# A change to a kernel

A Trainium2 kernel in raw Bass. Each change is traced through the code before it is run; then its result is given, and at the end why.

## The inputs

From the reference program:

~~~python
D_MODEL = 1024
BATCH = 1
SEQ = 1024
DEPTH = 2
GRID_W = 64
CTX_LEN = 256
EPS = 1e-6
POOL_GROUPS = 4
POOL_WINDOWS = (2, 4, 8, 16)
POOL_WIDTH = D_MODEL // 4
POOL_GROUP_DIM = POOL_WIDTH // POOL_GROUPS
HEAD_DIM = 128
N_Q_HEADS = (D_MODEL - POOL_WIDTH) // HEAD_DIM
N_KV_HEADS = 2
ATT_WIDTH = N_Q_HEADS * HEAD_DIM
KV_WIDTH = N_KV_HEADS * HEAD_DIM
Q_BLOCK = 128
ROPE_THETA = 10000.0
ROPE_FREQS = HEAD_DIM // 4
EVEN_SPLITS = (POOL_WIDTH, 2 * POOL_WIDTH, 2 * POOL_WIDTH + ATT_WIDTH,
               2 * POOL_WIDTH + ATT_WIDTH + KV_WIDTH, 2 * POOL_WIDTH + ATT_WIDTH + 2 * KV_WIDTH)
EVEN_IN = 2 * POOL_WIDTH + 2 * ATT_WIDTH + 2 * KV_WIDTH
EVEN_MIX = POOL_WIDTH + ATT_WIDTH
HY_ORDER = 2
HY_WIDTH = 3 * D_MODEL // 4
HY_EMB = 33
HY_BANDS = (HY_EMB - 1) // 2
HY_HIDDEN = 64
HY_DECAY_TARGET = 1e-2
HY_FAST_DECAY = 0.3
HY_SLOW_DECAY = 1.5
FN_WIDTH = D_MODEL - HY_WIDTH
ODD_IN = (HY_ORDER + 2) * HY_WIDTH + 2 * FN_WIDTH
ODD_MIX = HY_WIDTH + FN_WIDTH
def setup_inputs(seed=0):
    out = dict(first_inputs(seed))
    for name, value in second_inputs(seed + 1).items():
        if name != "x":
            out[name + "_2"] = value
    return out
def setup_inputs(seed=0):
    import zlib
    import numpy as np
    out = dict(_drawn_inputs(seed))
    spreads = {}
    factors = {'ctx': 8.0,
     'c_ctx': 5.512,
     'b_mod': 5.807,
     'norm_g': 2.7,
     'pool_scale': 5.599,
     'q_norm_g': 8.0,
     'k_norm_g': 8.0,
     'hy_conv_b': 8.0,
     'hy_b1': 7.104,
     'hy_b2': 5.239,
     'hy_freq': 8.0,
     'ssm_a_re_2': 200.0,
     'ssm_a_im_2': 28.344,
     'ssm_log_dt_2': 30.288,
     'ssm_b_re_2': 39.384,
     'ssm_b_im_2': 39.648,
     'ssm_c_re_2': 39.376,
     'ssm_c_im_2': 39.736}
    for name, (base, spread) in spreads.items():
        noise = np.random.default_rng([zlib.crc32(name.encode()), seed]).standard_normal(out[name].shape)
        drawn = base * np.exp(spread * noise) if base else spread * noise
        out[name] = jnp.asarray(drawn.astype(out[name].dtype))
    for name, factor in factors.items():
        out[name] = (out[name] * factor).astype(out[name].dtype)
    return out
~~~

## The kernel

This version passes the check below. Parts that the changes do not touch are left out, as marked.

~~~python
from contextlib import ExitStack
import numpy as np
import concourse.bass as bass
from concourse import mybir
F32 = mybir.dt.float32
F32R = mybir.dt.float32r
BF16 = mybir.dt.bfloat16
ALU = mybir.AluOpType
ACT = mybir.ActivationFunctionType
AX_X = mybir.AxisListType.X
P = 128
D = 1024
T = 1024
H = 512
KB = D // P
CTX = 256
# ... lines 17 to 22 left out
RING = 4
# ... lines 24 to 30 left out
        self.name, self.t0, self.tiles, self.n0, self.dram = name, t0, tiles, n0, dram
def plan():
    stages, t, n, dram = {}, 0, 0, 0
    for name, tiles, outs in (
        ("mod", 24, 0),
        ("ev_in", 24, 24),
        ("ev_out", 32, 8),
        ("fn_in", 4, 4),
        ("od_in", 24, 24),
# ... lines 40 to 52 left out
    ):
        if name.endswith("b"):
            stages[name] = Linear(name, t, tiles, n, stages[name[:-1] + "a"].dram)
        else:
            stages[name] = Linear(name, t, tiles, n, dram)
            dram += tiles
        t += tiles
        n += outs
    return stages
PLAN = plan()
# ... lines 63 to 69 stand in the diff
    pe = act = dve = pool = also = None
def span(base, it, step):
    return it * step + base if step else base
def build(nc, ins, out, stop=None):
    ctx = ExitStack()
    with ctx:
        _build(nc, ctx, ins, out, stop)
def _build(nc, ctx, ins, out, stop):
    def sb(name, words):
        return ctx.enter_context(nc.sbuf_tensor(name, [P, words], F32))
    def sem(name):
        return ctx.enter_context(nc.semaphore(name))
    XT_ = sb("resid", KB * T)
    WR = sb("w_ring", RING * TILE)
    with ExitStack() as first_use:
        HT_ = first_use.enter_context(nc.sbuf_tensor("hidden", [P, KB * T], F32))
        AR = first_use.enter_context(nc.sbuf_tensor("arena", [P, 29184], F32))
# ... lines 87 to 100 left out
    RINV = sb("rinv", T)
    SQ = sb("squares", 2 * H)
    IDENT = sb("ident", P)
    ONES = sb("ones", P)
    VEC = sb("vectors", N_VECS)
    MOD = sb("mods", 96)
    PS = ctx.enter_context(nc.psum_tensor("banks", [P, 8, H], F32))
    def ar(at, words, pattern=None, **kw):
        v = AR[:, at:at + words]
        return v.rearrange(pattern, **kw) if pattern else v
    def three(t, blocks, width):
        return t[:, 0:blocks * width].rearrange("p (k t) -> p k t", k=blocks)
    XT, HT = three(XT_, KB, T), three(HT_, KB, T)
    W = WR[:, :].rearrange("p (s k n) -> p s k n", s=RING, k=KB)
    def vec(name, i=0, n=1):
        c = VECS[name][0] + i
        return VEC[:, c:c + n]
# ... lines 118 to 120 left out
    w_done = [sem(f"w_done{s}") for s in range(RING)]
# ... lines 122 to 136 left out
    def slot(st, j):
        return (st.t0 + j) % RING
    def loads(st, j):
        return (st.t0 + j) // RING + 1
    def wait_tile(eng, st, j, it=None, tiles=0):
        eng.wait_ge(w_full[slot(st, j)], span(16 * loads(st, j), it, 16 * tiles // RING) if it is not None
                    else 16 * loads(st, j))
    def wait_sums(eng, st, j, it=None, tiles=0):
        eng.wait_ge(w_done[slot(st, j)], span(loads(st, j), it, tiles // RING) if it is not None
                    else loads(st, j))
    def wait_pair(eng, st, n, it=None, outs=0):
# ... lines 148 to 157 left out
    def pairs_done(st, outs):
        return [(evicted[p], (st.n0 + outs + 1 - p) // 2) for p in range(2)]
    G0 = PLAN["glu"].t0
    w_hi, w_lo = sem("w_hi"), sem("w_lo")
    def round_ahead(a, st, j, it=None, tiles=0):
# ... lines 163 to 168 left out
    def split_tile(p, st, j, bank, srcs, at, width, it=None, tiles=0, ks=range(KB), first=True, last=True,
# ... lines 170 to 180 left out
        mm.then_inc(w_done[slot(st, j)], 1)
    def matmul_tile(pe, st, j, n, src, it=None, tiles=0, outs=0, width=T, between=None):
        wait_tile(pe, st, j, it, tiles)
        wait_pair(pe, st, n, it, outs)
        s, b = slot(st, j), 2 * pair(st, n)
        for k in range(KB):
# ... lines 187 to 190 left out
            if between is not None:
                between(k)
        mm.then_inc(w_done[s], 1)
    S = []
    n_sem = {key: sem("n_" + key) for key in ("sq_ready", "sq_free", "stat", "mean_in", "centred", "root",
                                              "scaled", "shifted")}
# ... lines 197 to 203 stand in the diff
        segs = [(i, min(H, tokens - i)) for i in range(0, tokens, H)]
        layer = kind == "layer"
        uses = {"sq_ready": KB, "sq_free": KB, "stat": layer, "mean_in": layer, "centred": KB * layer,
                "root": 1, "scaled": KB, "shifted": KB * (shift is not None)}
# ... lines 208 to 211 left out
        class St(Stage):
            between = None
        NORMS[name] = St
        St.done = [(n_sem[key], n_count[key]) for key in ("shifted", "root", "scaled") if uses[key]]
# ... lines 216 to 222 left out
        def pe(pe_):
            wait_done(pe_, first)
            if layer:
                for k in range(summed, KB):
                    mean_block(k)
            for i, (a, w) in enumerate(segs):
                for k in range(KB):
                    j = i * KB + k
                    wait(pe_, "sq_ready", j + 1)
# ... lines 232 to 237 stand in the diff
            nc.scalar.activation(rinv[:, a:a + w], PS[:, 6 + i, 0:w], ACT.Sqrt, scale=1.0 / D,
                                 bias=EPS(eps)).then_inc(n_sem["root"], 1)
        def act_stats(a_, link):
            wait_done(a_, first)
            if layer:
                for i, (a, w) in enumerate(segs):
                    wait(a_, "mean_in", i + 1)
                    nc.scalar.activation(AR[:, scratch + a:scratch + a + w], PS[:, 4 + i, 0:w], ACT.Identity,
                                         scale=1.0 / D).then_inc(n_sem["stat"], 1)
# ... lines 247 to 252 stand in the diff
                        wait(a_, "sq_free", j - 1)
                    nc.scalar.activation(SQ[:, (j % 2) * H:(j % 2) * H + w], src[:, k, a:a + w],
                                         ACT.Square).then_inc(n_sem["sq_ready"], 1)
                    if j == KB + 1:
                        root(a_, 0)
            if len(segs) == 1:
                root(a_, 0)
        def act_shift(a_, link):
            if early is not None:
                wait_done(a_, after)
            for i, (a, w) in enumerate(segs):
                if shift is not None:
                    for k in range(KB):
                        wait(a_, "scaled", i * KB + k + 1)
                        nc.scalar.activation(dst[:, k, a:a + w], dst[:, k, a:a + w], ACT.Identity,
                                             bias=shift(k)).then_inc(n_sem["shifted"], 1)
        def dve(v_, link):
            wait_done(v_, after)
# ... lines 271 to 277 left out
            for i, (a, w) in enumerate(segs):
# ... lines 279 to 283 left out
                if i == 0 and St.between is not None:
                    St.between(v_, wait)
# ... lines 286 to 307 left out
        S.append(St)
        return St.done
    EPSV = sb("eps", 2)
    def EPS(e):
        return EPSV[:, 0:1] if e == RMS_EPS else EPSV[:, 1:2]
    vec_in, x_in, ctx_in, tab_in = sem("vec_in"), sem("x_in"), sem("ctx_in"), sem("tab_in")
    consts = sem("consts")
    cond_ready, mod_ready, mod_done = sem("cond_ready"), sem("mod_ready"), sem("mod_done")
    A_AV, A_AG, A_Q, A_K, A_BG, A_V = 0, 2080, 4128, 10272, 12832, 18976
    A_S0 = 21536
    CT = ar(A_Q, KB * CTX, "p (k t) -> p k t", k=KB)
    COS, SIN = ar(A_S0, T), ar(A_S0 + T, T)
    QN, RT = A_S0 + 2 * T, A_S0 + 2 * T + 2 * H
    CTN = ar(A_S0 + 2 * T + 4 * H, KB * CTX, "p (k t) -> p k t", k=KB)
    INVCNT = ar(A_BG, 2 * T, "p (b t) -> p b t", b=2)
# ... lines 323 to 328 stand in the diff
        done = [(mod_done, 2)]
# ... lines 330 to 397 stand in the diff
    EV = ([("val", 0), ("val", 1), ("gate", 0), ("gate", 1), ("k", 0), ("k", 1), ("kctx", 0), ("kctx", 1),
           ("v", 0), ("v", 1), ("vctx", 0), ("vctx", 1)] + [("q", i) for i in range(6)]
          + [("bgate", i) for i in range(6)])
    SEGS = []
    for _j, (_kind, _i) in enumerate(EV):
# ... lines 403 to 413 left out
    def head_dst(kind, i, h, w):
        if kind == "q":
            return Q0[:, i * T + h * H:i * T + h * H + w]
        if kind == "k":
            return K0[:, i, CTX + h * H:CTX + h * H + w]
        return K0[:, i, 0:CTX]
# ... lines 420 to 434 stand in the diff
                    if g >= 2:
# ... lines 436 to 446 left out
            for j, (kind, i) in enumerate(EV):
# ... lines 448 to 461 left out
                else:
                    matmul_tile(p, st, j, j, src, width=width,
                                between=lambda k: heads(j) if k == 1 else None)
            assert all(not segs_of(j) for j in range(len(EV) - 2, len(EV)))
        def act(a, link):
            st = EvIn.st
            wait_done(a, EvIn.after)
            for j in range(len(EV)):
# ... lines 470 to 495 left out
                for g, _, h, w, _r in segs_of(j):
# ... lines 497 to 499 left out
                    nc.scalar.activation(RINV[:, (g % 2) * H:(g % 2) * H + w], PS[:, 4 + g % 2, 0:w], ACT.Sqrt,
# ... lines 501 to 507 stand in the diff
                    kind, i = EV[j - 1]
# ... lines 509 to 512 left out
                    gain = vec("q_g" if kind == "q" else "k_g")
# ... lines 514 to 516 left out
                    dst = AR[:, QN + (r % 2) * H:QN + (r % 2) * H + w] if rotated else head_dst(kind, i, h, w)
# ... lines 518 to 522 left out
                for g, r, h, w, rotated in segs_of(j - 2):
                    if rotated:
# ... lines 525 to 529 left out
                        nc.vector.tensor_tensor(rt, PS[:, 6 + r % 2, 0:w], SIN[:, h * H:h * H + w],
# ... lines 531 to 533 left out
                        dst = head_dst(kind, i, h, w)
                        nc.vector.tensor_tensor(dst, dst, rt, ALU.add).then_inc(e_head, 1)
# ... lines 536 to 542 stand in the diff
                g_.wait_ge(evicted[pair(st, b)], (st.n0 + b) // 2 + 1)
                x = AV[:, b, :]
                link(tt(pa[:, 1:1040], x[:, 0:1039], x[:, 1:1040], ALU.add))
                link(tt(pb[:, 2:1039], pa[:, 1:1038], pa[:, 3:1040], ALU.add))
                if b == 1:
                    link(tt(pa[:, 4:1037], pb[:, 2:1035], pb[:, 6:1039], ALU.add))
                    link(tt(pb[:, 8:1032], pa[:, 4:1028], pa[:, 12:1036], ALU.add))
                for lo, s in ((0, pa), (64, pb)):
                    m = s[lo:lo + 64, 8:8 + T]
                    link(tt(m, m, INVCNT[lo:lo + 64, b, :], ALU.mult))
                    y = x[lo:lo + 64, 8:8 + T]
                    i_ = tt(y, m, y, ALU.subtract)
                    link(i_)
                nc.gpsimd.memset(FLAG[:, 1:2], 0.0).then_inc(pool_mix, 1)
            for g, (j, h, w, rotated) in enumerate(SEGS):
                if not rotated:
                    continue
                r = sum(s[3] for s in SEGS[:g])
                kind, i = EV[j]
                g_.wait_ge(e_qn, g + 1)
                nc.gpsimd.tensor_tensor(head_dst(kind, i, h, w), AR[:, QN + (r % 2) * H:QN + (r % 2) * H + w],
                                        COS[:, h * H:h * H + w], ALU.mult).then_inc(e_cos, 1)
# ... lines 565 to 569 left out
    a_qc, a_s, a_mx, a_neg, a_p, a_rs = (sem("a_" + x) for x in ("qc", "s", "mx", "neg", "p", "rs"))
    a_pn, a_t, a_pta, a_ptb, a_pv, a_o = (sem("a_" + x) for x in ("pn", "t", "pta", "ptb", "pv", "o"))
# ... lines 572 to 576 left out
    class Attention(Stage):
        name = "attention"
        after = EvIn.done
        done = [(a_o, UNITS), (pme, 4)]
        def cycles(eng, fn, link=None, per=0):
# ... lines 582 to 595 left out
            run(20, 28, False)
            run(28, 44, True)
# ... lines 598 to 605 stand in the diff
                        p.wait_ge(pme, h + 1)
                    nc.tensor.matmul(PS[:, 6 + h, :], POOLW_T[:, b, :], AV[:, b, 8 + h * H:8 + h * H + H],
                                     start=True, stop=True).then_inc(pm, 1)
            p.wait_ge(pme, 4)
            def scores(it, u):
                par, kv = u % 2, kv_of(u)
                p.wait_ge(a_qc, span(u + 1, it, 2) if it is not None else u + 1)
                if u >= 2:
                    p.wait_ge(a_pta, span(u - 1, it, 2) if it is not None else u - 1)
                    p.wait_ge(a_ptb, span(u - 1, it, 2) if it is not None else u - 1)
# ... lines 616 to 674 left out
        def dve(v, link):
# ... lines 676 to 702 left out
            def cycle(it, i):
# ... lines 704 to 713 left out
                if i >= 1:
                    q = (i - 1) % 2
                    v.wait_ge(a_pv, v_(i))
                    at = span((i - 1) * P, it, 2 * P) if it is not None else (i - 1) * P
                    nc.vector.tensor_tensor(HT_[:, bass.ds(at + 2 * T, P)], PS[:, 6 + q, 0:P],
                                            BG[:, bass.ds(at, P)], ALU.mult).then_inc(a_o, 1)
# ... lines 720 to 727 left out
        def pool(g, link):
            wait_done(g, Attention.after)
            def copy(it, u):
                v_ = lambda n: span(n, it, 2) if it is not None else n
                if u >= 2:
                    g.wait_ge(a_s, v_(u - 1))
                at = span(u * P, it, 2 * P) if it is not None else u * P
                nc.gpsimd.tensor_copy(AR[:, A_QC + (u % 2) * P:A_QC + (u % 2 + 1) * P],
                                      Q0[:, bass.ds(at, P)]).then_inc(a_qc, 1)
            copy(None, 0)
            copy(None, 1)
            with g.Fori(0, UNITS // 2 - 1) as it:
                copy(it, 2)
                copy(it, 3)
    S.append(Attention)
# ... lines 743 to 768 stand in the diff
            for n in range(8):
                wait_sums(v, st, 4 * n + 3)
                nc.vector.scalar_tensor_tensor(XT[:, n, :], bank2(pair(st, n)), mod(0, 2, n), XT[:, n, :],
# ... lines 772 to 778 stand in the diff
    spilled, unspilled = sem("spilled"), sem("unspilled")
    ev_out_done = done
    h1_done = norm_stage("n_x1", "rms", XT, HT, T, RMS_EPS, lambda k: mod(1, 1, k), lambda k: mod(1, 0, k),
                         ev_out_done, rinv=ar(12800, T))
    B_Z, B_X1, B_X2, B_K, B_Y, B_TMP = 0, 2048, 4096, 6144, 10240, 14336
    B_COLS, B_INVN, B_TAB = 16386, 16397, 16896
    COLS = ar(B_COLS, 11)
# ... lines 786 to 792 stand in the diff
    XO = [ar(B_X1, 2048, "p (b c) -> p b c", b=8), ar(B_X2, 2048, "p (b c) -> p b c", b=8)]
    M1 = XT
    C1 = float(np.float32(6.28125))
    C2 = float(np.float32(TWO_PI - 6.28125))
# ... lines 797 to 805 left out
    mlp_in, hp_mm, hp_arg, hp_sin = sem("mlp_in"), sem("hp_mm"), sem("hp_arg"), sem("hp_sin")
# ... lines 807 to 809 left out
    ANG, ROT_N = AR[0:64, E0 + T + 128:E0 + 2 * T + 128], AR[0:64, E0 + 2 * T + 128:E0 + 3 * T + 128]
    HDN1 = AR[0:64, E0 + 3 * T + 128:E0 + 4 * T + 128]
    class HyPrep(Stage):
        name = "hy_prep"
        done = [(hp_sin, 2)] + h1_done
        def pool(g, link):
            wait_done(g, Attention.done)
            g.dma_start(EMB, ins["hy_emb"]).then_inc(mlp_in, 16)
            g.dma_start(W1, ins["hy_w1"]).then_inc(mlp_in, 16)
            g.dma_start(W2, ins["hy_w2"]).then_inc(mlp_in, 16)
            g.dma_start(COLS, ins["hy_cols"]).then_inc(dft_in, 16)
            g.dma_start(ar(0, 8192, "p (i b t) -> p i b t", i=2, b=8),
                        ins["fn_seq"].rearrange("i (b p) t -> p i b t", p=P)).then_inc(seq_in, 16)
            for i in range(6):
                g.dma_start(TAB[:, i], ins["hy_dft"][i].rearrange("(b p) n -> p b n", p=P)).then_inc(dft_in, 16)
            wait_done(g, ev_out_done)
            g.dma_start(spill, XT).then_inc(spilled, 16)
        def products(p, i):
            p.wait_ge(mlp_in, 48)
            if i:
                p.wait_ge(hp_sin, 1)
# ... lines 831 to 833 left out
        def angles(v, link, i):
            v.wait_ge(hp_mm, 2 * (i + 1))
            if i:
                v.wait_ge(hp_sin, 1)
            link(nc.vector.tensor_scalar(ANG, PS[0:64, 5:7, :].rearrange("p b t -> p (b t)"),
# ... lines 839 to 848 stand in the diff
    FIN, FGT = ar(12288, 2048, "p (k t) -> p k t", k=2), ar(14336, 2048, "p (k t) -> p k t", k=2)
    CH = ar(8192, 1024, "p (i k n) -> p i k n", i=2, k=2)
# ... lines 851 to 854 left out
    class Fourier(Stage):
        name = "fn_in"
        st = PLAN["fn_in"]
        done = pairs_done(PLAN["fn_in"], 4) + [(f_out, 2)]
        def pool(g, link):
            wait_done(g, HyPrep.done)
            g.dma_start(CH, ins["fn_ch"].rearrange("i (k p) n -> p i k n", p=P)).then_inc(ch_in, 16)
            g.dma_start(FNW, ins["fn_w"].rearrange("(k p) n -> p k n", p=P)).then_inc(ch_in, 16)
        def pe(p):
            st = Fourier.st
            wait_done(p, HyPrep.done)
# ... lines 866 to 896 left out
        def act(a, link):
            st = Fourier.st
            wait_done(a, HyPrep.done)
            for n in range(4):
                wait_sums(a, st, n)
                dst = FIN[:, n, :] if n < 2 else FGT[:, n - 2, :]
# ... lines 903 to 929 left out
    g_h, g_dec, g_g, g_abs, g_sum, g_pm, g_inv = (sem("g_" + x) for x in ("h", "dec", "g", "abs", "sum", "pm", "inv"))
# ... lines 931 to 945 left out
    class Hyena(Stage):
        name = "od_in"
        st = PLAN["od_in"]
        done = pairs_done(PLAN["od_in"], 24) + [(g_d, 6)]
        def pool(g, link):
            wait_done(g, Fourier.done)
            for c in range(3):
                if c:
                    g.wait_ge(z_new, 8 * c)
                    g.wait_ge(i_skip, 2 * c)
                g.dma_start(SQ[:, 0:768], ins["hy_rows"][c]).then_inc(rows_in, 16)
                for o in range(2):
                    n = 2 * c + o
                    if n:
                        g.wait_ge(g_h, 8 * n)
                    g.dma_start(W3S[0:64, :], ins["hy_w3"][n]).then_inc(w3_in, 16)
                    g.wait_ge(z_t, 4 * (n + 1))
                    g.wait_ge(rows_in, 16 * (c + 1))
                    nc.gpsimd.tensor_tensor(Z1, Z1, SKIP[o].unsqueeze(1).broadcast_to([P, 8, 256]),
                                            ALU.mult).then_inc(i_skip, 1)
# ... lines 966 to 1043 left out
        def act(a, link):
            st = Hyena.st
            wait_done(a, Fourier.done)
            for c in range(3):
                if c:
                    a.wait_ge(g_d, 2 * c)
                for i in range(7):
# ... lines 1051 to 1062 left out
                    if i:
                        q, ii = 6 * c + i - 1, i - 1
                        dst = (Z1, XO[0], XO[1])[ii // 2]
# ... lines 1066 to 1207 left out
        st = PLAN["od_out"]
        done = pairs_done(PLAN["od_out"], 8)
        def pool(g, link):
            wait_done(g, Hyena.done)
            g.dma_start(HT, spill).then_inc(unspilled, 16)
# ... lines 1213 to 1232 left out
    at = [0]
# ... lines 1234 to 1268 left out
        done = [(s5_ready, 1)]
# ... lines 1270 to 1384 left out
        done = [(s5_part, KB)]
        def pool(g, link):
            tt = nc.gpsimd.tensor_tensor
            wait_done(g, x2_done)
            for q in range(4):
                if q:
                    S5Prep.powers_c(g, link, q)
                    g.wait_ge(s5_st, q)
                    S5Prep.phases(g, link, q)
                j0 = q * QP
                link(nc.gpsimd.tensor_copy(MAGC, M8[:, j0:j0 + QP].unsqueeze(2).broadcast_to([P, QP, NC])))
                nc.gpsimd.memset(MAGC[:, :, 0:1], 0.0).then_inc(s5_e, 1)
            wait_done(g, [(s5_st, 4), (s5_v, 4), (s5_k, 16)])
            for a, b, s_, v_, back in ((0, 6, y_out, 16 * CK * 3, y_in), (6, 8, y_out3, 16 * CK, y_in3)):
                g.wait_ge(s_, v_)
                g.dma_start(YT[:, a:b].rearrange("p k t c -> p k (t c)"),
                            y_dram.rearrange("(k p) t c -> p k (t c)", p=P)[:, a:b]).then_inc(back, 16)
# ... lines 1402 to 1573 left out
        st = PLAN["glu"]
        done = [(z_part, KB)]
# ... lines 1576 to 1632 left out
    done = split_residual("s5_out", "ln0", PTB, (z_part, 0), XT, [])
    done = norm_stage("ln0", "layer", XT, XT, T, LN_EPS, lambda k: vec("ln_mix_g", k), lambda k: vec("ln_mix_b", k),
                      done, summed=KB - 1)
# ... lines 1636 to 1638 left out
    PIECES = [range(a, min(a + KB, FB)) for a in range(0, FB, KB)]
    def ffn_half(i, half, norm, after):
# ... lines 1641 to 1645 left out
        def split_input(v, half, x0, shifted=None):
# ... lines 1647 to 1657 left out
        class St(Stage):
            name, also, done = down.name, gu.name, pairs_done(down, 8)
            def pe(p):
# ... lines 1661 to 1665 left out
                with p.Fori(0, 2) as it:
                    for n in range(4):
                        wait_pair(p, down, n, it, 4)
                        for c, ks in enumerate(PIECES):
                            if n == 0:
                                p.wait_ge(hid, hid0 + 2 + ks[-1] + 1)
                            split_tile(p, down, 3 * n + c, 2 * pair(down, n), [HHI, HLO], 0, H, it, 12, ks,
                                       first=(c == 0), last=(c == len(PIECES) - 1))
# ... lines 1674 to 1718 left out
    def ffn(i, after):
        for half in range(2):
            after = ffn_half(i, half, "ln%d" % i, [] if half else after)
# ... lines 1722 to 1724 left out
    SBD = 64
# ... lines 1726 to 1731 left out
    RROW, RB, RW = 4, 5, 3
# ... lines 1733 to 1735 left out
    MASK = ar(C0 + 7 * T + RROW * (T + 8) + (RB + RW) * H, P)
    assert C0 + 7 * T + RROW * (T + 8) + (RB + RW) * H + P <= 29184
# ... lines 1738 to 1744 stand in the diff
        qb, c, hd = UN[u % NU]
        return qb, c, hd, min(H, P * (qb + 1) - H * c)
# ... lines 1747 to 1756 left out
    class Stick(Stage):
        name = "qkv"
        st = PLAN["qkv"]
        after = ffn0_done
        done = [(sb_o, 2 * n_pairs), (sb_pv, BU)]
# ... lines 1762 to 1788 left out
        def pe(p):
# ... lines 1790 to 1793 left out
            for t in range(BU // 2 + 3):
                pp = 2 * t // NU
                if t < BU // 2:
# ... lines 1797 to 1799 left out
                    for s in (2 * t, 2 * t + 1):
                        if s >= 3:
                            p.wait_ge(sb_s, s - 2)
                        rows = slice(SBD * (s % 2), SBD * (s % 2) + SBD)
                        mm = nc.tensor.matmul(PS[:, 2 + s % 3, 0:w], QS[pp % 2][rows, qb * P:(qb + 1) * P],
                                              KS[pp % 2][rows, c * H:c * H + w], start=True, stop=not leads(s),
                                              skip_group_check=True)
# ... lines 1807 to 1822 left out
                if t >= 3:
# ... lines 1824 to 1830 left out
                    for b in range(w // P):
                        for hd in range(2):
                            mm = nc.tensor.matmul(PS[SBD * hd:SBD * hd + SBD, 7, (qb % 4) * P:(qb % 4 + 1) * P],
# ... lines 1834 to 1836 left out
                                                  skip_group_check=True)
                            if b == w // P - 1:
                                mm.then_inc(sb_pv, 1)
                if t < BU // 2 and pp + 1 < n_pairs:
                    e = 2 * t % NU
                    for kind, k in TILE_STEPS[e:e + (3 if e == NU - 2 else 2)]:
# ... lines 1843 to 1849 stand in the diff
            def linear(pp, i):
                wait_sums(a, Stick.st, 3 * pp + i)
                if i == 0:
                    nc.scalar.activation(VCH, bank2(0), ACT.Identity).then_inc(sb_vc, 1)
                else:
                    if pp >= 2:
                        a.wait_ge(sb_z, (pp - 1) * NU)
                    nc.scalar.activation((QS, KS)[i - 1][pp % 2], bank2(0), ACT.Identity).then_inc((sb_q, sb_k)[i - 1], 1)
# ... lines 1858 to 1860 left out
            for s in range(BU + 4):
# ... lines 1862 to 1871 left out
                if s >= 4:
# ... lines 1873 to 1877 left out
                    nc.scalar.activation(WT[u % RW][:, 0:w], PS[:, 5 + u % 2, 0:w], ACT.Identity).then_inc(sb_e, 1)
                if s < BU and s // NU + 1 < n_pairs and s % NU in (7, 16, 23):
                    i = (7, 16, 23).index(s % NU)
                    linear(s // NU + 1, i)
# ... lines 1882 to 1888 stand in the diff
                nc.vector.memset(RR[r][:, T:T + 1], 1.0).then_inc(sb_mask, 1)
            nc.vector.memset(FLAG[:, 2:3], 0.0).then_inc(sb_r, 1)
            for k in range(KB):
                v.wait_ge(xp_hi, k + 1)
                nc.vector.tensor_tensor(PTB[:, 1, k, :], XT[:, k, :], PTB[:, 0, k, :].bitcast(F32),
# ... lines 1894 to 1901 left out
            v.wait_ge(sb_mask, 1 + RROW)
            linear_v(0)
            for s in range(BU + 7):
                if s < BU:
                    w = unit(s)[3]
                    v.wait_ge(sb_s, s + 1)
                    if leads(s):
                        first = 1.0
                    else:
                        v.wait_ge(sb_r, s)
                        first = row_at(s, 1)[:, w - 1:w]
# ... lines 1913 to 1933 left out
    class OutputParts(Stage):
        name = "sb_parts"
        def act(a, link):
            wait_done(a, Stick.done)
            a.dma_start(HT, spill).then_inc(x2_back, 16)
            for k in range(KB):
                nc.scalar.activation(PTA[:, 0, k, :], XT[:, k, :], ACT.Identity).then_inc(o_hi, 1)
# ... lines 1941 to 1947 left out
    done = split_residual("sb_out", "ln1", PTA, (o_lo, 0), HT, [(x2_back, 16)])
    done = norm_stage("ln1", "layer", XT, XT, T, LN_EPS, lambda k: vec("ln_mix_g", 8 + k),
                      lambda k: vec("ln_mix_b", 8 + k), done,
                      summed=KB - 1)
    done = ffn(1, done)
# ... lines 1953 to 1955 left out
    for st in (PLAN[n] for n in PLAN if n in [s.name for s in stages] or n in [s.also for s in stages]):
        if runs and runs[-1][1] == st.t0 and runs[-1][2] + st.t0 - runs[-1][0] == st.dram:
            runs[-1][1] = st.t0 + st.tiles
        else:
            runs.append([st.t0, st.t0 + st.tiles, st.dram])
    n_tiles = runs[-1][1]
    if stop is not None:
        runs[-1][1] += RING
    block = ctx.enter_context(nc.Block())
# ... lines 1965 to 1971 stand in the diff
            with sp.Fori(1 if t0 == 0 else 0, (t1 - t0) // RING) as it:
                for s in range(RING):
                    sp.wait_ge(w_done[s], it if t0 == 0 else span(t0 // RING, it, 1))
                    sp.dma_start(W[:, s], ins["weights"][bass.ds(span(dram + s, it, RING), 1)]
                                 .rearrange("a p (k n) -> p (a k) n", k=KB)).then_inc(w_full[s], 16)
        result = out.rearrange("(k p) t -> p k t", p=P)
        if stop is not None:
            wait_done(sp, stages[-1].done)
            sp.dma_start(result, XT).then_inc(out_done, 16)
            sp.wait_ge(out_done, 16)
        else:
            for i in range(4):
                sp.wait_ge(n_sem["shifted"], n_count["shifted"] - 2 * KB + 4 * (i + 1))
                ks, ts = slice(4 * (i % 2), 4 * (i % 2) + 4), slice(i // 2 * H, (i // 2 + 1) * H)
                sp.dma_start(result[:, ks, ts], XT[:, ks, ts]).then_inc(out_done, 16)
            sp.wait_ge(out_done, 64)
# ... lines 1988 to 1994 left out
        link = Link(act, "act")
# ... lines 1996 to 2000 left out
        link = Link(dve, "dve")
# ... lines 2002 to 2006 left out
        link = Link(pool, "pool")
# ... lines 2008 to 2051 left out
def pack_vectors(x):
    cols = {
# ... lines 2054 to 2056 left out
    plain = {"b_mod": x["b_mod"], "norm_g": x["norm_g"], "pool_scale": x["pool_scale"], "q_g": x["q_norm_g"],
             "k_g": x["k_norm_g"], "conv_b": x["hy_conv_b"], "final_g": x["final_g"], "ssm_d": x["ssm_d_2"],
             "ln_mix_g": x["ln_mix_g_2"], "ln_mix_b": x["ln_mix_b_2"], "ln_ffn_g": x["ln_ffn_g_2"],
             "ln_ffn_b": x["ln_ffn_b_2"]}
    for name, a in plain.items():
        cols[name] = a.reshape(-1, P).T
    for name in ("hy_b1", "hy_b2", "hy_freq"):
# ... lines 2064 to 2069 stand in the diff
    inv_freq = 10000.0 ** (-np.arange(32) / 32)
    p = np.arange(P)
# ... lines 2072 to 2084 left out
def pack(inputs):
# ... lines 2086 to 2091 left out
    pool_w = np.zeros((2, P, P), np.float32)
# ... lines 2093 to 2098 left out
def more_arrays(x, arrays):
# ... lines 2100 to 2106 left out
    rows = np.concatenate([deltas.astype(f32).reshape(1, 3, 256), x["hy_skip"][0].reshape(2, 3, 256)])
# ... lines 2108 to 2115 left out
    first = np.ones((P, 1))
    first[0] = 0.0
# ... lines 2118 to 2123 left out
    st = np.outer(np.arange(T), np.arange(H)) % T
# ... lines 2125 to 2140 left out
def kernel(**inputs):
# ... lines 2142 to 2145 left out
    ins = {n: nc.dram_tensor("in_" + n, a.shape, F32, kind="ExternalInput").ap() for n, a in arrays.items()}
# ... lines 2147 to 2150 left out
~~~

## The check

Each version is built for the chip and then run in the instruction-level simulator with its race detector on. The run must end, and the outputs must be finite and agree with the reference within bounds. A version can fail by a data race, a semaphore race, a deadlock, NaN or inf, wrong values, a read of memory that it has not written, or a refusal by the build. The simulator fills memory that was never written with NaN and refuses most reads of bytes that still belong to an earlier tile.

## Change 1, to the kernel above

~~~diff
--- before.py
+++ after.py
@@ -63,7 +63,8 @@
 VECS = {}
 for _name, _n in (("cond", 16), ("b_mod", 48), ("norm_g", 16), ("pool_scale", 2), ("q_g", 1), ("k_g", 1),
                   ("conv_w", 54), ("conv_b", 18), ("hy_b1", 1), ("hy_b2", 1), ("hy_freq", 1), ("final_g", 8),
-                  ("ssm_d", 8), ("ln_mix_g", 16), ("ln_mix_b", 16), ("ln_ffn_g", 16), ("ln_ffn_b", 16)):
+                  ("ssm_d", 8), ("ln_mix_g", 16), ("ln_mix_b", 16), ("ln_ffn_g", 16), ("ln_ffn_b", 16),
+                  ("pick", 2)):
     VECS[_name] = (sum(n for _, n in VECS.values()), _n)
 N_VECS = sum(n for _, n in VECS.values())
 class Stage:
@@ -197,7 +198,7 @@
     n_count = dict.fromkeys(n_sem, 0)
     NORMS = {}
     def norm_stage(name, kind, src, dst, tokens, eps, gain, shift, after, scratch=0, rinv=None,
-                   early=None, summed=0):
+                   early=None, summed=0, seg_in=None, filler=None):
         rinv = RINV if rinv is None else rinv
         first = after if early is None else early[0]
         base = dict(n_count)
@@ -232,6 +233,8 @@
                     mm = nc.tensor.matmul(PS[:, 6 + i, 0:w], ONES[:, :], SQ[:, (j % 2) * H:(j % 2) * H + w],
                                           start=(k == 0), stop=(k == KB - 1))
                     mm.then_inc(n_sem["sq_free"], 1)
+                    if filler is not None:
+                        filler(pe_, j)
         def root(a_, i):
             a, w = segs[i]
             wait(a_, "sq_free", (i + 1) * KB)
@@ -247,6 +250,8 @@
             for i, (a, w) in enumerate(segs):
                 for k in range(KB):
                     j = i * KB + k
+                    if seg_in is not None and k == 0:
+                        a_.wait_ge(seg_in, 16 * (i + 1))
                     if layer:
                         wait(a_, "centred", j + 1)
                     if j >= 2:
@@ -323,6 +328,21 @@
     PA, PB = A_BG + 2 * T, A_BG + 2 * T + 1040
     AV = ar(A_AV, 2080, "p (b t) -> p b t", b=2)
     AG = ar(A_AG, 2 * T, "p (b t) -> p b t", b=2)
+    W3S = sb("w3_slice", H)
+    COND = W3S[:, 0:256].rearrange("p (k m) -> p k m", k=KB)
+    A_MROW = 6176
+    MROW = ar(A_MROW, 6 * H, "p (b n) -> p b n", b=6)
+    MROW_BANK = (0, 1, 2, 3, 5, 0)
+    mrow_out, mod_sum = sem("mrow_out"), sem("mod_sum")
+    def mod_rows(p, st, j, bank, at):
+        wait_tile(p, st, j)
+        for k in range(KB):
+            q = 32 * (k % 4)
+            mm = nc.tensor.matmul(PS[q:q + 32, bank, at:at + P], COND[:, k, :], W[:, slot(st, j), k, :],
+                                  start=(k < 4), stop=(k >= 4), skip_group_check=True)
+        mm.then_inc(w_done[slot(st, j)], 1)
+    def mod_turn(rows, at):
+        return nc.tensor.matmul(PS[:, 4, at:at + 2], rows, vec("pick", 0, 2), start=True, stop=True)
     class Setup(Stage):
         name = "mod"
         st = PLAN["mod"]
@@ -330,68 +350,101 @@
         def sp(s):
             s.dma_start(VEC[:, :], ins["vecs"]).then_inc(vec_in, 16)
         def loads(s):
+            x = ins["xT"].rearrange("(k p) t -> p k t", p=P)
             s.dma_start(CT, ins["ctxT"].rearrange("(k p) t -> p k t", p=P)).then_inc(ctx_in, 16)
-            s.dma_start(XT, ins["xT"].rearrange("(k p) t -> p k t", p=P)).then_inc(x_in, 16)
-            s.dma_start(COS, ins["rope"][0]).then_inc(tab_in, 16)
-            s.dma_start(SIN, ins["rope"][1]).then_inc(tab_in, 16)
-            s.dma_start(INVCNT, ins["invcnt"].rearrange("b p t -> p b t")).then_inc(tab_in, 16)
-            s.dma_start(IDENT[:, :], ins["ident"]).then_inc(tab_in, 16)
+            for i in range(2):
+                s.dma_start(XT[:, :, i * H:(i + 1) * H], x[:, :, i * H:(i + 1) * H]).then_inc(x_in, 16)
         def act(a, link):
             Setup.loads(a)
             a.wait_ge(vec_in, 16)
-            nc.scalar.activation(vec("cond", 0, 16), vec("cond", 0, 16), ACT.Silu).then_inc(cond_ready, 1)
+            a.wait_ge(consts, 4)
+            nc.scalar.activation(COND[:, :, 0:2], vec("cond", 0, 16).rearrange("p (k c) -> p k c", c=2),
+                                 ACT.Silu).then_inc(cond_ready, 1)
             for early in (CTX_EARLY, X_EARLY):
                 early[1][1](a, link)
+        def pool(g, link):
+            wait_sums(g, Setup.st, 11)
+            g.dma_start(ROT[:, :], ins["rope_swap"]).then_inc(tab_in, 16)
+            g.dma_start(COS, ins["rope"][0]).then_inc(tab_in, 16)
+            g.dma_start(SIN, ins["rope"][1]).then_inc(tab_in, 16)
+            g.dma_start(INVCNT, ins["invcnt"].rearrange("b p t -> p b t")).then_inc(tab_in, 16)
+            g.dma_start(IDENT[:, :], ins["ident"]).then_inc(tab_in, 16)
+            g.dma_start(POOLW_T, ins["pool_w"].rearrange("b p n -> p b n")).then_inc(tab_in, 16)
+        def tile(p, j):
+            b = j // 4
+            if j == 20:
+                p.wait_ge(mrow_out, 1)
+            mod_rows(p, Setup.st, j, MROW_BANK[b], (j % 4) * P)
+        def between(first):
+            return lambda p, j: Setup.tile(p, first + j // 2) if j % 2 else None
+        def turn(p, tiles):
+            for j in tiles:
+                p.wait_ge(mrow_out, j // 4 + 1)
+                mm = mod_turn(MROW[:, j // 4, (j % 4) * P:(j % 4 + 1) * P], 2 * j)
+            mm.then_inc(mod_sum, 1)
         def pe(p):
-            st = PLAN["mod"]
             p.wait_ge(cond_ready, 1)
-            for a, b in ((0, 3), (3, 6)):
-                with p.Fori(a, b) as it:
-                    for j in range(4):
-                        wait_tile(p, st, j, it, 4)
-                        s = slot(st, j)
-                        for k in range(KB):
-                            mm = nc.tensor.matmul(PS[:, 4, bass.ds(it * 8 + 2 * j, 2)], W[:, s, k, :],
-                                                  vec("cond", 2 * k, 2), start=(k == 0), stop=(k == KB - 1))
-                        mm.then_inc(w_done[s], 1)
-                if a == 0:
-                    for early in (CTX_EARLY, X_EARLY):
-                        early[1][0](p)
+            p.wait_ge(vec_in, 16)
+            for j in range(2):
+                Setup.tile(p, j)
+            for early in (CTX_EARLY, X_EARLY):
+                early[1][0](p)
+            for j in range(14, 16):
+                Setup.tile(p, j)
+            Setup.turn(p, range(16))
+            for j in range(16, 24):
+                Setup.tile(p, j)
+            Setup.turn(p, range(16, 24))
+        def rows_out(v, b):
+            wait_sums(v, Setup.st, 4 * b + 3)
+            nc.vector.tensor_copy(MROW[:, b, :], PS[:, MROW_BANK[b], :]).then_inc(mrow_out, 1)
         def dve(v, link):
+            nc.vector.memset(W3S[:, 0:256], 0.0).then_inc(consts, 1)
             nc.vector.memset(ONES[:, :], 1.0).then_inc(consts, 1)
             nc.vector.memset(EPSV[:, 0:1], RMS_EPS).then_inc(consts, 1)
             nc.vector.memset(EPSV[:, 1:2], LN_EPS).then_inc(consts, 1)
-            for early in (CTX_EARLY, X_EARLY):
-                early[1][2](v, link)
-            for s in range(RING):
-                v.wait_ge(w_done[s], 6)
-            modulation(link, 0)
-            v.wait_ge(tab_in, 64)
-            v.wait_ge(x_in, 16)
+            Setup.rows_out(v, 0)
+            CTX_EARLY[1][2](v, link)
+            for b in range(1, 4):
+                Setup.rows_out(v, b)
+            X_EARLY[1][2](v, link)
+            v.wait_ge(vec_in, 16)
+            v.wait_ge(mod_sum, 1)
+            modulation(link, 0, 0, 16)
+            v.wait_ge(x_in, 32)
             v.wait_ge(ctx_in, 16)
             nc.vector.memset(AR[:, A_AV:A_AV + 2080], 0.0).then_inc(mod_done, 1)
+        def gates(v, link):
+            for b in (4, 5):
+                Setup.rows_out(v, b)
+            v.wait_ge(mod_sum, 2)
+            modulation(link, 0, 16, 24)
     S.append(Setup)
-    def modulation(link, layer):
-        m = MOD[:, 48 * layer:48 * layer + 48].rearrange("p (n c) -> p n c", c=2)
-        link(nc.vector.tensor_tensor(m, PS[:, 4, 48 * layer:48 * layer + 48].rearrange("p (n c) -> p n c", c=2),
-                                     vec("b_mod", 24 * layer, 24).unsqueeze(2).broadcast_to([P, 24, 2]), ALU.add))
-        nc.vector.scalar_tensor_tensor(m[:, 8:16, :], m[:, 8:16, :], 1.0,
-                                       vec("norm_g", 8 * layer, 8).unsqueeze(2).broadcast_to([P, 8, 2]),
-                                       ALU.add, ALU.mult).then_inc(mod_done, 1)
+    def modulation(link, layer, n0, n1):
+        at = 48 * layer
+        m = MOD[:, at:at + 48].rearrange("p (n c) -> p n c", c=2)
+        last = nc.vector.tensor_tensor(
+            m[:, n0:n1, :], PS[:, 4, at + 2 * n0:at + 2 * n1].rearrange("p (n c) -> p n c", c=2),
+            vec("b_mod", 24 * layer + n0, n1 - n0).unsqueeze(2).broadcast_to([P, n1 - n0, 2]), ALU.add)
+        if n0 == 0:
+            link(last)
+            last = nc.vector.scalar_tensor_tensor(m[:, 8:16, :], m[:, 8:16, :], 1.0,
+                                                  vec("norm_g", 8 * layer, 8).unsqueeze(2).broadcast_to([P, 8, 2]),
+                                                  ALU.add, ALU.mult)
+        last.then_inc(mod_done, 1)
     def mod(layer, what, k, c=0):
         i = 2 * (24 * layer + 8 * what + k) + c
         return MOD[:, i:i + 1]
-    CTX_EARLY, X_EARLY = [[(ctx_in, 16), (consts, 3)]], [[(x_in, 16), (consts, 3)]]
+    CTX_EARLY, X_EARLY = [[(ctx_in, 16), (consts, 4)]], [[(consts, 4)]]
     done = norm_stage("n_ctx", "rms", CT, CTN, CTX, RMS_EPS, lambda k: mod(0, 1, k, 1), lambda k: mod(0, 0, k, 1),
-                      Setup.done, rinv=ar(A_AG, CTX), early=CTX_EARLY)
+                      Setup.done, rinv=ar(A_AG, CTX), early=CTX_EARLY, filler=Setup.between(2))
     h0_done = norm_stage("n_x0", "rms", XT, HT, T, RMS_EPS, lambda k: mod(0, 1, k), lambda k: mod(0, 0, k), done,
-                         early=X_EARLY)
+                         early=X_EARLY, seg_in=x_in, filler=Setup.between(6))
     ROT = sb("rope_swap", P)
     Q0, BG = ar(A_Q, 6 * T), ar(A_BG, 6 * T)
     K0 = ar(A_K, N_KV * KEYS, "p (h t) -> p h t", h=N_KV)
     V0 = ar(A_V, (KEYS // P) * N_KV * HD, "p (b n) -> p b n", b=KEYS // P)
     POOLW_T = ar(A_S0 + 6144, 2 * P, "p (b n) -> p b n", b=2)
-    rot_in, pw_in = sem("rot_in"), sem("pw_in")
     e_sq, e_ss, e_root, e_qn = sem("e_sq"), sem("e_ss"), sem("e_root"), sem("e_qn")
     e_rot, e_rt, e_cos, e_head = sem("e_rot"), sem("e_rt"), sem("e_cos"), sem("e_head")
     pool_mix = sem("pool_mix")
@@ -420,15 +473,12 @@
     class EvIn(Stage):
         name = "ev_in"
         st = PLAN["ev_in"]
-        after = h0_done
+        after = h0_done + [(mod_done, 3)]
         done = pairs_done(PLAN["ev_in"], 24) + [(e_head, N_ROT), (pool_mix, 2), (e_qn, len(SEGS))]
-        def sp(s):
-            s.dma_start(ROT[:, :], ins["rope_swap"]).then_inc(rot_in, 16)
-            s.dma_start(POOLW_T, ins["pool_w"].rearrange("b p n -> p b n")).then_inc(pw_in, 16)
         def pe(p):
             st = EvIn.st
             wait_done(p, EvIn.after)
-            p.wait_ge(rot_in, 16)
+            p.wait_ge(tab_in, 96)
             def heads(j):
                 for g, _, h, w, _r in segs_of(j - 1):
                     p.wait_ge(e_sq, g + 1)
@@ -501,7 +551,9 @@
                                          scale=1.0 / HD, bias=EPS(RMS_EPS)).then_inc(e_root, 1)
         def dve(v, link):
             st = EvIn.st
+            Setup.gates(v, link)
             wait_done(v, EvIn.after)
+            v.wait_ge(tab_in, 96)
             for j in range(len(EV) + 2):
                 ss = segs_of(j - 1)
                 for n, (g, r, h, w, rotated) in enumerate(ss):
@@ -536,7 +588,7 @@
         def pool(g_, link):
             st = EvIn.st
             wait_done(g_, EvIn.after)
-            g_.wait_ge(tab_in, 64)
+            g_.wait_ge(tab_in, 96)
             pa, pb = ar(PA, 1040), ar(PB, 1040)
             tt = nc.gpsimd.tensor_tensor
             for b in range(2):
@@ -598,8 +650,7 @@
             run(44, UNITS + 1, False)
         def pe(p):
             wait_done(p, Attention.after)
-            p.wait_ge(pw_in, 16)
-            p.wait_ge(tab_in, 64)
+            p.wait_ge(tab_in, 96)
             for b in range(2):
                 for h in range(2):
                     if b:
@@ -743,26 +794,30 @@
     class EvOut(Stage):
         name = "ev_out"
         st = PLAN["ev_out"]
-        done = pairs_done(PLAN["ev_out"], 8) + [(mod_done, 3)]
+        done = pairs_done(PLAN["ev_out"], 8) + [(mod_done, 4)]
+        rows = ar(13824, 768, "p (i n) -> p i n", i=2)
         def pe(p):
             st = EvOut.st
             wait_done(p, Attention.done)
-            def modulation_tile(n, i):
-                j, c = 4 * n + i, 48 + 2 * (3 * n + i)
-                wait_tile(p, st, j)
-                for k in range(KB):
-                    mm = nc.tensor.matmul(PS[:, 4, c:c + 2], W[:, slot(st, j), k, :], vec("cond", 2 * k, 2),
-                                          start=(k == 0), stop=(k == KB - 1))
-                mm.then_inc(w_done[slot(st, j)], 1)
             for n in range(8):
+                if n:
+                    p.wait_ge(mrow_out, 6 + n)
                 for i in range(3):
-                    modulation_tile(n, i)
+                    mod_rows(p, st, 4 * n + i, 7, i * P)
                 matmul_tile(p, st, 4 * n + 3, n, MT)
                 if n in (4, 6):
                     HyPrep.products(p, n // 2 - 2)
+                p.wait_ge(mrow_out, 6 + n + 1)
+                for i in range(3):
+                    mm = mod_turn(EvOut.rows[:, n % 2, i * P:(i + 1) * P], 48 + 2 * (3 * n + i))
+            mm.then_inc(mod_sum, 1)
         def act(a, link):
             wait_done(a, Attention.done)
-            HyPrep.sines(a)
+            for n in range(8):
+                if n in (5, 7):
+                    HyPrep.sine(a, (n - 5) // 2)
+                wait_sums(a, EvOut.st, 4 * n + 2)
+                nc.scalar.activation(EvOut.rows[:, n % 2, :], PS[:, 7, 0:384], ACT.Identity).then_inc(mrow_out, 1)
         def dve(v, link):
             st = EvOut.st
             wait_done(v, Attention.done)
@@ -772,7 +827,8 @@
                                                ALU.mult, ALU.add).then_inc(evicted[pair(st, n)], 1)
                 if n in (4, 6):
                     HyPrep.angles(v, link, n // 2 - 2)
-            modulation(link, 1)
+            v.wait_ge(mod_sum, 3)
+            modulation(link, 1, 0, 24)
     S.append(EvOut)
     done = EvOut.done
     spill = nc.dram_tensor("resid_spill", (D, T), F32, kind="Internal").ap().rearrange("(k p) t -> p k t", p=P)
@@ -786,7 +842,6 @@
     INVN = ar(B_INVN, 256)
     TAB = ar(B_TAB, 6 * 4 * H, "p (i b n) -> p i b n", i=6, b=4)
     FCE, FCO, FSE, FSO, ICE, ISE = (TAB[:, i] for i in range(6))
-    W3S = sb("w3_slice", H)
     HDN = RINV
     CWSW = SQ[:, :].rearrange("p (m n) -> p m n", m=2)
     Z1 = ar(B_Z, 2048, "p (b c) -> p b c", b=8)
@@ -839,10 +894,9 @@
                                          vec("hy_b%d" % (i + 1))[0:64], vec("hy_freq")[0:64], ALU.add, ALU.mult))
             reduce_angle(v, link, ANG, ROT_N)
             nc.vector.memset(FLAG[:, 0:1], 0.0).then_inc(hp_arg, 1)
-        def sines(a):
-            for i, dst in enumerate((HDN1, HDN[0:64, :])):
-                a.wait_ge(hp_arg, i + 1)
-                nc.scalar.activation(dst, ANG, ACT.Sin).then_inc(hp_sin, 1)
+        def sine(a, i):
+            a.wait_ge(hp_arg, i + 1)
+            nc.scalar.activation((HDN1, HDN[0:64, :])[i], ANG, ACT.Sin).then_inc(hp_sin, 1)
     S.append(HyPrep)
     SEQ = ar(0, 8192, "p (i b t) -> p i b t", i=2, b=8)
     FAB = ar(8192, 4096, "p (b n) -> p b n", b=8)
@@ -1738,7 +1792,7 @@
     UN = [(4 * half + b, c, hd) for half in (1, 0) for b in range(4) for c in range(half, -1, -1) for hd in range(2)]
     NU = len(UN)
     BU = NU * n_pairs
-    tri_in, sb_mask = sem("tri_in"), sem("sb_mask")
+    sb_mask = sem("sb_mask")
     sb_q, sb_k, sb_vc, sb_vt, sb_v = (sem("sb_" + x) for x in ("q", "k", "vc", "vt", "v"))
     sb_z, sb_s, sb_r, sb_w, sb_t, sb_e, sb_pv, sb_o = (sem("sb_" + x) for x in ("z", "s", "r", "w", "t", "e", "pv", "o"))
     def unit(u):
@@ -1843,7 +1897,7 @@
                         Stick.portion(p, pp + 1, kind, k)
         def act(a, link):
             wait_done(a, Stick.after)
-            a.dma_start(MASK, ins["tri"]).then_inc(tri_in, 16)
+            a.dma_start(MASK, ins["tri"]).then_inc(tab_in, 16)
             a.dma_start(spill, XT).then_inc(x2_spilled, 16)
             for k in range(KB):
                 nc.scalar.activation(PTB[:, 0, k, :], XT[:, k, :], ACT.Identity).then_inc(xp_hi, 1)
@@ -1882,7 +1936,7 @@
                     round_ahead(a, Stick.st, 3 * (s // NU + 1) + i)
         def dve(v, link):
             wait_done(v, Stick.after)
-            v.wait_ge(tri_in, 16)
+            v.wait_ge(tab_in, 112)
             nc.vector.tensor_copy(IDENT_B[:, :], IDENT[:, :])
             nc.vector.tensor_copy(MASK_B[:, :], MASK).then_inc(sb_mask, 1)
             for r in range(RROW):
@@ -1965,7 +2019,6 @@
     @block.sync
     def _(sp):
         Setup.sp(sp)
-        EvIn.sp(sp)
         for s in range(RING):
             sp.dma_start(W[:, s], ins["weights"][s].rearrange("p (k n) -> p k n", k=KB)).then_inc(w_full[s], 16)
         for t0, t1, dram in runs:
@@ -2064,6 +2117,7 @@
         col = np.zeros((P, 1), np.float32)
         col[0:64, 0] = x[name][0]
         cols[name] = col
+    cols["pick"] = (np.arange(P)[:, None] % 32 == np.arange(2)[None]).astype(np.float32)
     return np.concatenate([cols[name] for name in VECS], 1)
 def shape_tables():
     t = np.arange(T)
~~~

### Trace

1. Hunks in order.
   - VEC gains "pick" (2 words).
   - `norm_stage` gains `seg_in` and `filler`.
   - W3S moves earlier and lends COND. New names are MROW at arena 6176, `mrow_out` and `mod_sum`.
   - Setup changes: x loads in two halves on `x_in`, tables move to the pool queue on `tab_in`, and mod tiles become row sums in banks 0, 1, 2, 3, 5, 0 with turns into bank 4.
   - `modulation` takes a range, and `mod_done` now counts to 4.
   - `rot_in`, `pw_in` and `tri_in` merge into `tab_in`.
   - EvOut uses bank 7 and `rows` at 13824, and `sines` becomes `sine`.
   - The host packs `pick`.

2. Row-sum arithmetic. `mod_rows` writes PS[q:q+32, bank, at:at+128] from COND[:, k, :] (128x32) and W (128x128). For k=0..3, `start=(k < 4)` opens quadrants 0, 32, 64 and 96; k=4..7 add to the same quadrants. The start clears the has_written bits of the whole bank in that quadrant. Do earlier tiles in the bank suffer? Their sums are complete and only bits are cleared, as the Trainium skill's PSUM page says. `pick` has p%32 == c, so the turn rows.T @ pick adds the four partial rows of condition c and yields [128, 2] at column 2j. The value equals the old one.

3. COND contents. The memset of W3S[:, 0:256] is one of four `consts` increments. ACT does `a.wait_ge(consts, 4)` and then writes columns 0:2, and PE waits on `cond_ready`. All 32 columns are written before use. Hyena's W3S load comes after EvOut, the last reader of COND.

4. PE tile order. Tiles 0 and 1 run first. CTX has 8 steps, and odd steps 1, 3, 5, 7 give tiles 2..5. X has 16 steps, odd ones giving 6..13. Then come 14 and 15, turns 0..15, tiles 16..23 and turns 16..23. Ring order is unbroken. Tile 20 reuses bank 0 after `mrow_out` >= 1.

5. Can DVE and PE block each other? DVE's rows_out(0) needs tile 3, issued at CTX step 3. That needs `sq_ready` from ACT, which needs consts and `sq_free`. Turns for j=12..15 need `mrow_out` 4, from rows_out(3), which precedes X_EARLY on DVE and needs tile 15. The last turns need 5 and 6, from `gates` in EvIn.dve, after the norm stages. Those norms need `mod_done` 2, which follows `mod_sum` 1. No cycle appears.

6. PSUM collisions. DVE reads bank 4 in modulation(0, 0, 16). PE next writes bank 4 only after `mrow_out` 5, which DVE gives after that read. Bank 5 is read before `mod_done` 3, and EvIn.pe waits for that through `EvIn.after`. CTX root reads bank 6 on ACT before the squares that let PE restart bank 6. This place is ordered.

7. Arena. CT is 4128..6176 and MROW 6176..9248; K0 starts at 10272, CTN ends at 27680 and POOLW_T is 27680..27936. INVCNT starts at 12832. The table writes meet none of these. Nothing printed reads the tables before `tab_in` 96, the full sum of six DMAs. MASK makes 112 and is issued after Stick.after, downstream of the waits at 96.

8. x halves. The lines are
   `for i in range(2): s.dma_start(XT[:, :, i * H:(i + 1) * H], ...).then_inc(x_in, 16)`
   and in act_stats
   `if seg_in is not None and k == 0: a_.wait_ge(seg_in, 16 * (i + 1))`.
   Both DMAs are issued back to back on the ACT queue, with no wait between. At i=0 ACT waits for 16 and squares XT[:, k, 0:512]. What ensures that the 16 are the first DMA's? Each of the 16 DMA engines posts its own +1 when its share lands. A fast engine can post for both halves while a slow one has posted for neither. With eight engines two halves ahead and eight at zero, the count is 16 and half of the first slice may be stale. The Trainium skill's DMA page names this arithmetic for two DMAs in flight on one semaphore and asks for one semaphore per in-flight slot; it also denies that completion is FIFO per issuing engine. X_EARLY's remaining condition is `[(consts, 4)]`, and CTX's wait on `ctx_in` concerns another DMA. Nothing closes the question. The wait at 16 can be met by increments of either DMA. The wait at i=1 (32) is the full total and sound, as is DVE's `v.wait_ge(x_in, 32)`.

9. The passing code's other prefix need is telling: the pool waits `y_out` for blocks 0..6 and a separate `y_out3` for the rest, so the two parts there do not share a count. That supports the finding but does not prove it.

10. EvOut. For n=0..7, ACT copies bank 7 to rows[n % 2] and raises `mrow_out` to 7+n. PE turns wait for 6+n+1, and the next rows wait for 6+n. The rewrite of rows[0] at n=2 follows w_done of later tiles, issued after turn 0. sine(0) at n=5 needs angles at n=4, fed by products(0) at n=4. products(1) at n=6 needs `hp_sin` 1, already given. sine(1) at n=7 needs angles after n=6. No hang. The rows region 13824..14592 lies above rinv (12800..13824); E0 is left out, so its overlap with the MLP buffers cannot be decided.

11. Increments to `mrow_out` come from DVE up to 6 and from ACT afterwards, separated by EvIn and Attention. `mod_done` comes from DVE alone, 1..4, in order.

12. Space. The printed tensors sum to 52947 words, 211,788 bytes, against about 212,992. Growth is 8 bytes plus possible padding; W3S only moves. The total with the left-out tensors cannot be formed. PE operands are legal: output quadrants start at 0/32/64/96, N is 128 or 2.

13. Weighing. Arithmetic, banks and progress hold. The one open place is the prefix wait on `x_in` at 16 with two DMAs in flight, which a detector of semaphore races should report at the first X square. Its data-race consequence on XT is the same fault seen later. Should the simulator treat one queue's DMAs as completing in order, the version would pass. The forecast is a semaphore race.

Verdict before the run: it fails with a semaphore race (chance of passing: 32 in 100).

### Result

The version failed with a semaphore race.

~~~text
SemaphoreRace: Activation (I-11765) waits for semaphore $124 x_in >= 16, which can be met by Activation (I-11740) (incremented it to 16) and also by Activation (I-11741) (incremented it to 32): on hardware the wait may pass after either.
~~~

## Trying a fix

Step 8 found this fault: the wait `x_in >= 16` is the `seg_in` wait at i=0, and I-11740 and I-11741 are the two half loads of XT. The repair gives each half its own semaphore; the DVE wait at 32 is split to match.

~~~diff
--- before.py
+++ after.py
@@ -252,5 +252,5 @@
                     j = i * KB + k
                     if seg_in is not None and k == 0:
-                        a_.wait_ge(seg_in, 16 * (i + 1))
+                        a_.wait_ge(seg_in[i], 16)
                     if layer:
                         wait(a_, "centred", j + 1)
@@ -317,4 +317,5 @@
         return EPSV[:, 0:1] if e == RMS_EPS else EPSV[:, 1:2]
     vec_in, x_in, ctx_in, tab_in = sem("vec_in"), sem("x_in"), sem("ctx_in"), sem("tab_in")
+    x_in_b = sem("x_in_b")
     consts = sem("consts")
     cond_ready, mod_ready, mod_done = sem("cond_ready"), sem("mod_ready"), sem("mod_done")
@@ -354,5 +355,5 @@
             s.dma_start(CT, ins["ctxT"].rearrange("(k p) t -> p k t", p=P)).then_inc(ctx_in, 16)
             for i in range(2):
-                s.dma_start(XT[:, :, i * H:(i + 1) * H], x[:, :, i * H:(i + 1) * H]).then_inc(x_in, 16)
+                s.dma_start(XT[:, :, i * H:(i + 1) * H], x[:, :, i * H:(i + 1) * H]).then_inc((x_in, x_in_b)[i], 16)
         def act(a, link):
             Setup.loads(a)
@@ -412,5 +413,6 @@
             v.wait_ge(mod_sum, 1)
             modulation(link, 0, 0, 16)
-            v.wait_ge(x_in, 32)
+            v.wait_ge(x_in, 16)
+            v.wait_ge(x_in_b, 16)
             v.wait_ge(ctx_in, 16)
             nc.vector.memset(AR[:, A_AV:A_AV + 2080], 0.0).then_inc(mod_done, 1)
@@ -440,5 +442,5 @@
                       Setup.done, rinv=ar(A_AG, CTX), early=CTX_EARLY, filler=Setup.between(2))
     h0_done = norm_stage("n_x0", "rms", XT, HT, T, RMS_EPS, lambda k: mod(0, 1, k), lambda k: mod(0, 0, k), done,
-                         early=X_EARLY, seg_in=x_in, filler=Setup.between(6))
+                         early=X_EARLY, seg_in=(x_in, x_in_b), filler=Setup.between(6))
     ROT = sb("rope_swap", P)
     Q0, BG = ar(A_Q, 6 * T), ar(A_BG, 6 * T)
~~~

Each half load now has its own semaphore, and 16 is its full count, so no other DMA can meet either wait. DVE still waits for both halves. One semaphore is added, but change 1 removed three and added two, so the total equals that of the passing kernel. What remains is a fault hidden behind this one, likely in the `rows` buffer at 13824 against the left-out `E0`, or in SBUF space. A pass is more likely than not. Chance of passing: 72 in 100.

The patched version stopped with an error in the simulator.

~~~text
RuntimeError: Attempt to update semaphore #126 tab_in but it's being used by a software dma
~~~

### A second try, on top of the first

The semaphore race on `x_in` is no longer reported; another fault that it hid now shows. The message says that `tab_in`, #126, is in use by a software DMA when something else tries to update it. `Setup.pool` raises `tab_in` with six DMAs from the Pool queue, which are software DMAs, to 96. The only other printed increment is `a.dma_start(MASK, ins["tri"]).then_inc(tab_in, 16)`, a hardware DMA from the ACT queue, meant to make 112. Replacing `tri_in` there set the fault off. A repair can count MASK on a semaphore that only hardware DMAs raise. `x_in_b` is raised once, from the ACT queue, and ACT waits for its 16 long before MASK. MASK then makes 32, the full total, with no further semaphore. No other printed semaphore mixes the two kinds.

~~~diff
--- before.py
+++ after.py
@@ -1900,5 +1900,5 @@
         def act(a, link):
             wait_done(a, Stick.after)
-            a.dma_start(MASK, ins["tri"]).then_inc(tab_in, 16)
+            a.dma_start(MASK, ins["tri"]).then_inc(x_in_b, 16)
             a.dma_start(spill, XT).then_inc(x2_spilled, 16)
             for k in range(KB):
@@ -1939,5 +1939,5 @@
         def dve(v, link):
             wait_done(v, Stick.after)
-            v.wait_ge(tab_in, 112)
+            v.wait_ge(x_in_b, 32)
             nc.vector.tensor_copy(IDENT_B[:, :], IDENT[:, :])
             nc.vector.tensor_copy(MASK_B[:, :], MASK).then_inc(sb_mask, 1)
~~~

All increments of `tab_in` now come from the Pool queue, and all of `x_in_b` from the ACT queue. Both waits for 16 on `x_in_b` see a single DMA, because MASK is issued after ACT itself waited for those 16, and the DVE wait for 32 takes the full total. IDENT is covered by the earlier `tab_in` wait at 96. Since the run likely reached the MASK load, little of the change remains unexercised; wrong values at the end are the main risk. Chance of passing: 85 in 100.

The patched version passed the check.

The run confirms both cures in the simulator; the patched version was not run on a chip. Each half load has its own wait for a full 16, so the squares of the first half can still start before the second half lands. The patch gives up the shared count of the two halves on `x_in` and the sharing of `tab_in` with MASK, whose count now follows that of the second half on `x_in_b`. The stop at `tab_in` shows that MASK, as issued from the ACT queue, could not stay on a semaphore that the Pool queue's DMAs raise.

## Why change 1 failed

By the Trainium skill's DMA page, a DMA's 16 arrives as separate increments from engines that finish independently, so two DMAs in flight on one semaphore can fill a count of 16 before either has landed. Issue order on the queue does not help. In the passing kernel one DMA filled all of XT and the wait was for its full 16.

The second fault has another rule: the simulator refuses to let a hardware DMA update a semaphore that software DMAs use. Order does not excuse it, so issuing MASK after the waits at 96 was no protection. The DMA page has DMAs issued from GpSimd generated in software and those from ACT in hardware, and it asks for a dedicated semaphore. Before the change, `tri_in` kept MASK apart.

On a chip. The DMA page records stale reads on trn2 from two DMAs in flight on one semaphore, so ACT could square stale words of XT; that is not run here. The runs do not show what the shared `tab_in` would do there.

The trace in hindsight. The forecast was right. Step 8 decided it: its example of eight engines two halves ahead gives 8 × 2 = 16 with half of the first slice unlanded. The first message settles step 13's doubt whether the simulator treats one queue's DMAs as completing in order: it does not. Step 7 checked the order of the MASK load on `tab_in` and missed that Pool and ACT DMAs share it, the second fault. So step 13 is false where it calls the wait on `x_in` "The one open place". Step 9 is false in a detail: "blocks 0..6". The slice `YT[:, a:b]` with a=0, b=6 covers blocks 0 to 5; the comparison with `y_out3` stands. Step 12's total of 52947 words recounts with `TILE` at 1024; its definition is left out, but the eight blocks of `P` columns that `mod_rows` reads from a slot give it. Step 10 left the `E0` overlap undecided because `E0` is defined in left-out lines. The pass of the patched version, which keeps both layouts, raised no fault there.

To carry over. When a change splits one DMA into several that share a semaphore, check every wait below the full total: unless the later DMA is issued only after the earlier has completed, such a wait names no particular DMA. It must then become a wait for the full total, or each part needs its own semaphore. When a change merges semaphores, check also which queue raises each: a software DMA and a hardware DMA must not share one.
